# A change to a kernel

A Trainium2 kernel in raw Bass. Each change is traced through the code before it is run; then its result is given, and at the end why.

## The inputs

From the reference program:

~~~python
D_MODEL = 2048
BATCH = 1
SEQ = 512
DEPTH = 1
CHUNK = 64
Q_BLOCK = 128
HEAD_DIM = 128
N_FOX_HEADS = D_MODEL // (2 * HEAD_DIM)
N_RET_HEADS = D_MODEL // (2 * HEAD_DIM)
D_FOX = N_FOX_HEADS * HEAD_DIM
D_RET = N_RET_HEADS * HEAD_DIM
D_MIX = D_FOX + D_RET
D_IN = 3 * D_FOX + N_FOX_HEADS + 4 * D_RET
N_GROUPS = 4
EXPERTS_PER_GROUP = 8
N_EXPERTS = N_GROUPS * EXPERTS_PER_GROUP
TOP_K = 2
D_EXPERT = D_MODEL // 4
MOE_BLOCK = 128
ROPE_BASE = 10000.0
EPS = 1e-6
FORGET_BIAS_INIT = 3.0
kernel_name = "hybrid_fox_retention_hmoe_adaln"
_drawn_inputs = setup_inputs
def setup_inputs(seed: int = 0) -> dict:
    key = jax.random.key(seed)
    ks = jax.random.split(key, 20)
    L, D = DEPTH, D_MODEL
    nrm = jax.random.normal
    return {
        "x": nrm(ks[0], (BATCH, SEQ, D), jnp.float32),
        "c": nrm(ks[1], (BATCH, D), jnp.float32),
        "w_ada": nrm(ks[2], (L, D, 6 * D), jnp.float32) * D ** -0.5,
        "b_ada": 0.02 * nrm(ks[3], (L, 6 * D), jnp.float32),
        "norm1_w": 1.0 + 0.01 * nrm(ks[4], (L, D), jnp.float32),
        "w_in": nrm(ks[5], (L, D, D_IN), jnp.float32) * D ** -0.5,
        "forget_bias": FORGET_BIAS_INIT + 0.1 * nrm(ks[6], (L, N_FOX_HEADS), jnp.float32),
        "q_norm_w": 1.0 + 0.01 * nrm(ks[7], (L, HEAD_DIM), jnp.float32),
        "k_norm_w": 1.0 + 0.01 * nrm(ks[8], (L, HEAD_DIM), jnp.float32),
        "ret_norm_w": 1.0 + 0.01 * nrm(ks[9], (L, D_RET), jnp.float32),
        "w_out": nrm(ks[10], (L, D_MIX, D), jnp.float32) * D_MIX ** -0.5,
        "norm2_w": 1.0 + 0.01 * nrm(ks[11], (L, D), jnp.float32),
        "w_coarse": nrm(ks[12], (L, D, N_GROUPS), jnp.float32) * D ** -0.5,
        "b_coarse": 0.01 * nrm(ks[13], (L, N_GROUPS), jnp.float32),
        "w_fine": nrm(ks[14], (L, N_GROUPS, D, EXPERTS_PER_GROUP), jnp.float32) * D ** -0.5,
        "b_fine": 0.01 * nrm(ks[15], (L, N_GROUPS, EXPERTS_PER_GROUP), jnp.float32),
        "w1": nrm(ks[16], (L, N_EXPERTS, D, D_EXPERT), jnp.float32) * D ** -0.5,
        "w3": nrm(ks[17], (L, N_EXPERTS, D, D_EXPERT), jnp.float32) * D ** -0.5,
        "w2": nrm(ks[18], (L, N_EXPERTS, D_EXPERT, D), jnp.float32) * D_EXPERT ** -0.5,
    }
def setup_inputs(seed=0):
    import zlib
    import numpy as np
    out = dict(_drawn_inputs(seed))
    spreads = {}
    factors = {'norm1_w': 4.779,
     'forget_bias': 2.883,
     'q_norm_w': 5.334,
     'k_norm_w': 4.419,
     'ret_norm_w': 3.284,
     'norm2_w': 2.886,
     'b_coarse': 3.705,
     'b_fine': 6.961}
    for name, (base, spread) in spreads.items():
        noise = np.random.default_rng([zlib.crc32(name.encode()), seed]).standard_normal(out[name].shape)
        drawn = base * np.exp(spread * noise) if base else spread * noise
        out[name] = __import__('jax').numpy.asarray(drawn.astype(out[name].dtype))
    for name, factor in factors.items():
        out[name] = (out[name] * factor).astype(out[name].dtype)
    return out
~~~

## The kernel

This version passes the check below. Parts that the changes do not touch are left out, as marked.

~~~python
from contextlib import ExitStack
import numpy as np
import concourse.bass as bass
from concourse import mybir
from concourse.alu_op_type import AluOpType as ALU
F32 = mybir.dt.float32
F32R = mybir.dt.float32r
I32 = mybir.dt.int32
U32 = mybir.dt.uint32
ACT = mybir.ActivationFunctionType
AX = mybir.AxisListType
P = 128
D = 2048
S = 512
HD = 128
NH = 8
KT = D // P
TT = S // P
COLS = 512
HG = COLS // HD
D_IN = 3 * 1024 + NH + 4 * 1024
NG, EPG = 4, 8
NE = NG * EPG
DE = 512
FT = DE // P
EPS = 1e-6
BIG = 1.0e30
FOX_CHUNKS, RET_CHUNKS, GROUPS = 3, 4, 2
FOX_COL = (1024, 0, 2048)
FORGET_COL = 3072
RET_COL = (3080, 4104, 5128, 6152)
WC = KT // 2
WRING = 4
FOX_W, RET_W = FOX_CHUNKS * WC, RET_CHUNKS * WC
Z_RET = GROUPS * FOX_CHUNKS
Z_OUT = Z_RET + GROUPS * RET_CHUNKS
N_OUT = D // COLS
ADA = 1024
ADA0_GROUPS = 2 * D // ADA
ADA0_RING = 4
ADA_GROUPS = 2
ADA_BODY = ADA_GROUPS * KT
UNITS = HG * TT
SLOTS = 64
MAX_ITEMS = NE + (2 * S - 1) // SLOTS + 1
ITEM_PIECES = 12
RAW = 6
SPL = 4
Y_AFTER, UV_AFTER, SILU_AFTER, A_AFTER = 1, 8, 9, 10
NOWHERE = 8191
TABLE = MAX_ITEMS + 2
# ... lines 52 to 61 left out
    pair = np.concatenate([np.eye(SLOTS), np.eye(SLOTS)]).astype(np.float32)
# ... lines 63 to 81 left out
    def __init__(self, eng, sem, base):
        self.eng, self.sem, self.base, self.n = eng, sem, base, 0
    def __call__(self, ins):
        self.n += 1
        ins.then_inc(self.sem, 1)
        self.eng.wait_ge(self.sem, self.base + self.n)
def hybrid_block(nc, A, out):
    ctx = ExitStack()
    with ctx:
        size = 212832
        ctx.enter_context(nc.sbuf_tensor("arena", [P, size // 4], F32))
        origin = 16512
        def at(name, shape, dtype, offset):
            n = 4 * int(np.prod(shape[1:]))
            assert offset % 32 == 0 and offset + n <= size, (name, offset, n)
            return nc.alloc_sbuf_tensor_at(name, shape, dtype, offset=origin + offset)
        def dram(name, shape, dtype=F32):
            return nc.dram_tensor(name, shape, dtype, kind="Internal").ap()
        def sem(name):
            return ctx.enter_context(nc.semaphore(name))
        psum = ctx.enter_context(nc.psum_tensor("psum", [P, 8, 512], F32))
# ... lines 103 to 127 left out
        x1 = at("x1", [P, TT, D], F32, B0)
# ... lines 129 to 154 left out
        ada0_raw = at("ada0_raw", [P, ADA0_RING, 2 * ADA], F32, B0)
        ada0_acc = at("ada0_acc", [P, 2, ADA], F32, B0 + 32768)
        x_st = at("x_st", [P, 2, D], F32, B0 + 49152)
        vec_rows = at("vec_rows", [P, P], F32, B0 + 69632)
        head_rows = at("head_rows", [10, P], F32, B0 + 70144)
        c_tmp = at("c_tmp", [P, KT], F32, B0 + 70656)
        g1_row = at("g1_row", [P, 2, COLS], F32, 49152)
        mod_rows_sb = at("mod_rows_sb", [64, P], F32, 57344)
        mix_tmp = at("mix_tmp", [P, COLS], F32, 55552)
        ss2 = at("ss2", [P, TT, N_OUT], F32, 57856)
        sq2 = at("sq2", [P, COLS], F32, 58368)
        R0 = 163680
        m_raw = at("m_raw", [P, RAW, D], F32, R0)
        scale2 = at("scale2", [P, D], F32, R0 + 4 * 8192)
        shift2 = at("shift2", [P, D], F32, R0 + 5 * 8192)
        m_hi = at("m_hi", [P, SPL, D], F32R, 0)
        m_lo = at("m_lo", [P, SPL, D], F32R, 32768)
        pair = at("pair", [P, SLOTS], F32, 65536)
# ... lines 173 to 185 left out
        y_sb = at("y_sb", [SLOTS, D], F32, 100352)
        strict = at("strict", [P, P], F32, C0 + 512)
        ones2 = at("ones2", [P, P], F32, C0 + 1024)
        iota = at("iota", [P, SLOTS], F32, C0 + 1536)
        route_b = at("route_b", [P, NG + NE], F32, C0 + 1792)
        entry = at("entry", [P, 2, 2 * TT], F32, C0 + 1952)
        route_w = at("route_w", [P, KT, NG + NE], F32, 53248)
        h2 = at("h2", [P, 3, D], F32, 67584)
        h2T = at("h2T", [P, 2, KT, P], F32, 94208)
        where = [110592]
        def small_buffer(name, shape, dtype=F32):
            offset = where[0]
            where[0] += (4 * int(np.prod(shape[1:])) + 31) // 32 * 32
            return at(name, shape, dtype, offset)
# ... lines 200 to 240 left out
        mod_flat = mod_dram.rearrange("a b -> (a b)")
# ... lines 242 to 308 left out
        ot_out = sem("ot_out")
        mod_ready = sem("mod_ready")
        modT_done = sem("modT_done")
        modT_out = sem("modT_out")
        mod_stored = sem("mod_stored")
        o_in = [sem(f"o_in{i}") for i in range(3)]
        x_again = sem("x_again")
        g1_in = [sem(f"g1_in{i}") for i in range(2)]
        mix_out = sem("mix_out")
        x1_ready = sem("x1_ready")
        x1_square = sem("x1_square")
        r2_ready = sem("r2_ready")
        row2_in = sem("row2_in")
        route_in = sem("route_in")
        h2_ready = sem("h2_ready")
        h2_stored = [sem(f"h2_stored{i}") for i in range(3)]
        ms2_ready = sem("ms2_ready")
        h2T_done = sem("h2T_done")
        h2T_out = sem("h2T_out")
        logit_done = sem("logit_done")
        logitT_done = sem("logitT_done")
# ... lines 330 to 360 left out
        y0_scaled = sem("y0_scaled")
        fin_ready = sem("fin_ready")
        fin_stored = [sem(f"fin_stored{i}") for i in range(2)]
        block = ctx.enter_context(nc.Block())
        HEAD_CONSTS = 8
        ATTN_CONSTS = 3
        ROUTE_CONSTS = 11
        def extra_pieces(c):
            return 2 if c % 3 == 2 else 1
        def hold(eng, semaphore, value):
            eng.wait_ge(semaphore, value)
            eng.sem_inc(held, 1)
        def wait_z(eng, z, t):
            if t < TT - 1:
                eng.wait_ge(z_done, (TT - 1) * z + t + 1)
            else:
                eng.wait_ge(w_used, WRING + WC * (z + 1))
        def head_out(k):
            if k < 10:
                return o_back[:, k, :]
            return o_back2[:, k - 10, :] if k < 12 else ret_out[:, k - 12, :]
        @block.sync
        def _(sp):
            with sp.Fori(0, ADA0_GROUPS) as g:
                for n in range(KT // 2):
                    hold(sp, ada0_used, KT * g + 2 * n + 2)
                    sp.dma_start(ada0_raw[:, n % ADA0_RING, :].rearrange("p (k n) -> p k n", k=2),
                                 w_ada[:, 2 * n:2 * n + 2, bass.ds(ADA * g, ADA)]).then_inc(ada0_in[n % ADA0_RING], 16)
            def load_w(src, col, c, w0):
                hold(sp, w_split, w0 + c + 1)
                k = 2 * (c % WC)
                sp.dma_start(w_raw[:, c % WRING, :].rearrange("p (k n) -> p k n", k=2),
                             src[:, k:k + 2, bass.ds(col, COLS)]).then_inc(w_in_sem[c % WRING], 16)
            def load_ada(j, a0, group0):
                hold(sp, ada_used, a0 + j + 1)
                sp.dma_start(ada_raw[:, j % 2, :],
                             w_ada[:, j % KT, bass.ds(2 * D + ADA * (group0 + j // KT), ADA)]).then_inc(ada_in[j % 2], 16)
            with sp.Fori(0, GROUPS) as g:
                j = 0
# ... lines 400 to 417 left out
            def load_item(i, e):
                for c in range(ITEM_PIECES):
                    hold(sp, m_split, ITEM_PIECES * i + c + 1)
                    if c < 8:
                        src = (w1, w3)[c % 2][e, :, 4 * DE * (c // 2):4 * DE * (c // 2 + 1)]
                    else:
                        src = w2[e, :, c - 8, :]
                    sp.dma_start(m_raw[:, c % RAW, :], src).then_inc(m_in[c % RAW], 16)
# ... lines 426 to 438 left out
        def _(pool):
# ... lines 440 to 458 left out
            def inverse_root(src, dst, n, count):
                chain(pool.tensor_scalar(dst, src, 1.0 / count, EPS, ALU.mult, ALU.add))
                return pool.tensor_tensor(dst, dst, minus_half[:, 0:n], ALU.pow)
# ... lines 462 to 472 left out
            with pool.Fori(0, GROUPS) as g:
# ... lines 474 to 478 left out
                hold(pool, o_out, 1 + HG * g + HG)
                pool.dma_start(o_dram[bass.ds(HG * g, HG)].rearrange("k p s -> p k s"), o_stage[:, :, :]).then_inc(o_stored, 16)
                hold(pool, o_stored, 16 * (g + 1))
                pool.sem_inc(stage_free, 1)
            links = links + 2 * GROUPS
            pool.wait_ge(o_out, 1 + HG * GROUPS)
            with pool.Fori(0, GROUPS) as g:
# ... lines 486 to 488 left out
                body = Chain(pool, pool_chain, links + HG * g)
                for h in range(HG):
                    hold(pool, sq_ready, 2 * GROUPS + HG * g + h + 1)
                    cols = slice(TT * h, TT * (h + 1))
                    body(pool.tensor_scalar(rstd[:, cols], ssq[:, cols], 1.0 / HD, EPS, ALU.mult, ALU.add))
                    pool.tensor_tensor(rstd[:, cols], rstd[:, cols], minus_half[:, 0:TT], ALU.pow).then_inc(rs_ready, 1)
                hold(pool, ot_out, HG * g + HG)
                pool.dma_start(o_dram[bass.ds(NH + HG * g, HG)].rearrange("k p s -> p k s"), ret_out[:, :, :]).then_inc(o_stored, 16)
            links = links + HG * GROUPS
            chain = Chain(pool, pool_chain, links)
            pool.wait_ge(modT_out, 1)
            pool.dma_start(mod_dram, mod_rows_sb[:, :]).then_inc(mod_stored, 16)
            pool.wait_ge(mod_stored, 16)
            pool.wait_ge(act_split, 2 * KT)
            pool.wait_ge(o_stored, 16 * (GROUPS + GROUPS))
            for t in range(TT):
                pool.dma_start(x1[:, t, :], x_rows[t]).then_inc(x_again, 16)
            pool.dma_start(shift2[:, :], mod_flat[D:2 * D].partition_broadcast(P)).then_inc(row2_in, 16)
            pool.dma_start(scale2[:, :], mod_flat[2 * D:3 * D].partition_broadcast(P)).then_inc(row2_in, 16)
            pool.memset(ones2[:, :], 1.0).then_inc(consts_set, 1)
            pool.dma_start(route_w[:, :, 0:NG], A["w_coarse"].rearrange("l (p k) g -> (l p) k g", k=KT)).then_inc(route_in, 16)
            for gr in range(NG):
                pool.dma_start(route_w[:, :, NG + EPG * gr:NG + EPG * (gr + 1)],
                               A["w_fine"][0, gr].rearrange("(p k) e -> p k e", k=KT)).then_inc(route_in, 16)
            pool.dma_start(route_b[:, 0:NG], A["b_coarse"].to_broadcast([P, NG])).then_inc(route_in, 16)
            pool.dma_start(route_b[:, NG:], A["b_fine"].rearrange("l g e -> l (g e)").to_broadcast([P, NE])).then_inc(route_in, 16)
            for table_of, name in ((strict[:, :], "strict"), (iota[:, :], "iota"), (entry[:, :, :], "entry")):
                pool.dma_start(table_of, A[name]).then_inc(route_in, 16)
            with pool.Fori(0, N_OUT // 2) as m:
                for s in range(2):
                    hold(pool, mix_out, TT * (2 * m + s) + 1)
                    pool.dma_start(g1_row[:, s, :],
                                   mod_flat[bass.ds(COLS * (2 * m + s), COLS)].partition_broadcast(P)).then_inc(g1_in[s], 16)
            pool.wait_ge(ms2_ready, 1)
            chain(pool.tensor_scalar(ms2[:, :], ms2[:, :], 1.0 / D, EPS, ALU.mult, ALU.add))
            pool.tensor_tensor(r2[:, :], ms2[:, :], minus_half[:, 0:TT], ALU.pow).then_inc(r2_ready, 1)
            pool.dma_start(pair[:, :], A["pair"]).then_inc(route_in, 16)
            for t in range(TT):
                pool.wait_ge(h2_ready, t + 1)
                pool.dma_start(h2_dram[P * t:P * (t + 1), :], h2[:, t % 3, :]).then_inc(h2_stored[t % 3], 16)
            for n in range(3):
                pool.wait_ge(h2_stored[n], 32 if n == 0 else 16)
            pool.wait_ge(h2T_done, 4 * TT)
# ... lines 532 to 536 left out
            def gather():
                pool.indirect_dma_start(out=xg[:, :], out_offset=None, in_=h2_dram,
                                        in_offset=bass.IndirectOffsetOnAxis(ap=idx_in[:, 0:1], axis=0),
                                        bounds_check=S - 1, oob_is_err=False).then_inc(xg_in, 16)
# ... lines 541 to 544 left out
            def scatter(column, n):
                pool.tensor_copy(idx_out[:, :], table[:, 1, bass.ds(column, 1)]).then_inc(idx_ready, 1)
                hold(pool, idx_ready, n)
                hold(pool, y_ready, column + 2)
                pool.indirect_dma_start(out=y_dram, out_offset=bass.IndirectOffsetOnAxis(ap=idx_out[:, 0:1], axis=0),
                                        in_=y_sb[:, :], in_offset=None,
                                        bounds_check=2 * S - 1, oob_is_err=False).then_inc(y_scattered, 16)
                hold(pool, y_scattered, 16 * column + 16)
            with pool.Fori(0, items) as i:
                hold(pool, xgT_done, 2 * i + 2)
                hold(pool, xg_in, 16 * i + 16)
                pool.tensor_copy(idx_in[:, :], table[:, 0, bass.ds(i + 2, 1)]).then_inc(idx_ready, 1)
                hold(pool, idx_ready, 2 * i + 2)
                gather()
# ... lines 559 to 564 left out
            hold(pool, xgT_done, 2 * items + 2)
            pool.dma_start(g2_row[:, :], mod_flat[3 * D:4 * D].partition_broadcast(P)).then_inc(g2_in, 16)
            for t in range(2):
                pool.dma_start(y_in[:, t, :, :], y_rows[t]).then_inc(y_back[t], 16)
# ... lines 569 to 576 left out
        def _(act):
# ... lines 578 to 581 left out
            for t in range(TT):
                act.wait_ge(x_in[t % 2], 16 * (t // 2 + 1))
                if t > 0:
                    act.wait_ge(x_square, t)
                act.activation(square_out[:, :], x_st[:, t % 2, :], ACT.Square, accum_out=ssq[:, t:t + 1]).then_inc(x_square, 1)
                if t > 0:
                    for q in range(4):
# ... lines 589 to 602 left out
            act.activation(f_e[:, :], f_e[:, :], ACT.Ln, bias=ones[0:NH, :]).then_inc(f_log, 1)
            def round_w(c, w0, r0):
                act.wait_ge(w_in_sem[c % WRING], 16 * (r0 + c // WRING + 1))
                act.wait_ge(w_used, w0 + c + 1)
                act.activation(w_hi[:, c % WRING, :], w_raw[:, c % WRING, :], ACT.Copy).then_inc(w_rounded, 1)
            def take_z(dst, z):
                for t in range(TT):
                    wait_z(act, z, t)
                    act.activation(dst[:, t, :], psum[:, t, :], ACT.Copy).then_inc(z_out, 1)
            def take_heads(dst, n, h, scale):
                act.wait_ge(tr_done, n + 1)
                act.activation(dst[:, h, :], psum[:, 6 + h % 2, :], ACT.Copy, scale=scale).then_inc(tr_out, 1)
# ... lines 615 to 628 left out
            act.sem_inc(z_out, TT)
            act.sem_inc(tr_out, 2)
            act.sem_inc(s_exp, 2)
            act.sem_inc(pt_out, 2)
            act.sem_inc(o_out, 1)
            act.sem_inc(rv_out, 2)
            with act.Fori(0, GROUPS) as g:
                z0 = FOX_CHUNKS * g
                for c in range(FOX_W):
                    round_w(c, FOX_W * g, FOX_W // WRING * g)
                    if c == 9:
                        take_z(zst, z0)
                    if 13 <= c <= 16:
# ... lines 642 to 658 left out
            with act.Fori(0, GROUPS) as g:
# ... lines 660 to 690 left out
                for h in range(HG):
                    act.wait_ge(ot_done, HG * g + h + 1)
                    act.activation(ret_out[:, h, :], psum[:, 4 + h, :], ACT.Copy,
                                   scale=head_cols[:, bass.ds(2 + HG * g + h, 1)]).then_inc(ot_out, 1)
            act.wait_ge(modT_done, 1)
            act.activation(mod_rows_sb[:, :], psum[0:64, 5, 0:P], ACT.Copy).then_inc(modT_out, 1)
            for k in range(KT):
                if k in (0, 5, 10):
                    act.wait_ge(o_in[k // 5], 16)
                if k == 12:
                    act.wait_ge(ot_out, HG * GROUPS)
                act.activation(act_hi[:, k, :], head_out(k), ACT.Copy).then_inc(act_rounded, 1)
            w_first = GROUPS * (FOX_W + RET_W)
            def square_x1(n):
                for t in range(TT):
                    act.wait_ge(x1_ready, TT * n + t + 1)
                    act.wait_ge(x1_square, TT * n + t + 1)
                    act.activation(sq2[:, :], x1[:, t, bass.ds(COLS * n, COLS)], ACT.Square,
                                   accum_out=ss2[:, t, bass.ds(n, 1)]).then_inc(x1_square, 1)
            act.sem_inc(x1_square, 1)
            with act.Fori(0, N_OUT // 2) as m:
                for c in range(2 * WC):
                    round_w(c, w_first + 2 * WC * m, w_first // WRING + 2 * WC // WRING * m)
                    if c == WC + 1:
                        square_x1(2 * m)
                square_x1(2 * m + 1)
            def take_logitT(t):
                act.wait_ge(logitT_done, t + 1)
                if t >= 2:
                    act.wait_ge(logit_done, t - 1)
                act.activation(logitT[:, t % 2, :], psum[0:NG + NE, 4, 0:P], ACT.Copy).then_inc(logitT_out, 1)
            for t in range(TT):
                if t > 0:
# ... lines 724 to 730 left out
            def round_x(half, n):
                act.wait_ge(xgT_done, n + 1)
                act.activation(xT[:, 8 * half:8 * half + 8, 0, :], psum[:, 6, :].rearrange("p (k s) -> p k s", s=SLOTS), ACT.Copy).then_inc(xT_rounded, 1)
# ... lines 734 to 739 left out
            def take_y_low(i):
                act.wait_ge(m_used, SPL + ITEM_PIECES * i)
                act.wait_ge(y_ready, i + 1)
                act.activation(y_low[:, :].rearrange("p (b n) -> p b n", b=4), psum[SLOTS:P, 0:4, :], ACT.Copy).then_inc(y_low_out, 1)
# ... lines 744 to 768 left out
        def _(dve):
# ... lines 770 to 782 left out
            with dve.Fori(0, ADA0_GROUPS // 2) as m:
                for a in range(2):
                    for k in range(KT):
# ... lines 786 to 796 left out
                        if k == 3:
                            dve.wait_ge(x_rstd, 2 * m + a + 1)
                            dve.tensor_scalar(x_st[:, a, :], x_st[:, a, :], rstd[:, bass.ds(2 * m + a, 1)], None, ALU.mult).then_inc(x_normed, 1)
            def scale_h(k):
                dve.tensor_scalar(act32[:, k, :], act32[:, k, :], mod_cols[:, 16 + k:17 + k], mod_cols[:, k:k + 1],
                                  ALU.mult, ALU.add).then_inc(h_scaled, 1)
# ... lines 803 to 830 left out
            def split_w(c, w0):
                dve.wait_ge(w_rounded, w0 + c + 1)
                dve.tensor_tensor(w_lo[:, c % WRING, :], w_raw[:, c % WRING, :], w_hi[:, c % WRING, :].bitcast(F32),
                                  ALU.subtract).then_inc(w_split, 1)
            def sum_ada(j, a0, r0):
                dve.wait_ge(ada_in[j % 2], r0 + 16 * (j // 2 + 1))
                dve.wait_ge(ada_used, a0 + j + 2)
                dve.scalar_tensor_tensor(ada_acc[:, :], ada_raw[:, j % 2, :], c_cols[:, j % KT:j % KT + 1], ada_acc[:, :],
                                         ALU.mult, ALU.add).then_inc(ada_used, 1)
            def take_ada(group, bank, chain):
                dve.wait_ge(ada_sum, group + 1)
                at8 = bass.ds(32 + 8 * group, 8)
                dve.tensor_tensor(mod_cols[:, at8], psum[:, bank, 0:8], vec_cols[:, at8], ALU.add).then_inc(ada_taken, 1)
                chain(dve.memset(ada_acc[:, :], 0.0))
            def square_heads(z, chain):
                dve.wait_ge(z_out, TT * z + 2 * TT)
                for t in range(TT):
                    chain(dve.tensor_tensor(sq[:, :], zst[:, t, :], zst[:, t, :], ALU.mult))
                    r = dve.tensor_reduce(ssq[:, HG * t:HG * t + HG], sq[:, :].rearrange("p (h d) -> p h d", d=HD), AX.X, ALU.add)
                    if t < TT - 1:
                        chain(r)
                r.then_inc(sq_ready, 1)
            def norm_heads(n):
                dve.wait_ge(rs_ready, n + 1)
                zv = zst[:, :, :].rearrange("p t (h d) -> p (t h) d", d=HD)
                dve.tensor_tensor(zv, zv, rstd[:, :].unsqueeze(2).broadcast_to([P, KT, HD]), ALU.mult).then_inc(z_normed, 1)
            def attention_dve(p, g, chain):
                for u in (2 * p, 2 * p + 1):
                    n = P * (u % TT + 1)
                    dve.wait_ge(s_done, UNITS * g + u + 1)
                    dve.tensor_reduce(row_max[:, u % 2:u % 2 + 1], psum[:, 4 + u % 2, 0:n], AX.X, ALU.max, negate=True).then_inc(s_max, 1)
                for u in (2 * p, 2 * p + 1):
                    n = P * (u % TT + 1)
                    dve.wait_ge(s_exp, 2 + UNITS * g + u + 1)
                    chain(dve.reciprocal(row_inv[:, u % 2:u % 2 + 1], row_sum[:, u % 2:u % 2 + 1]))
                    dve.tensor_scalar(probs[:, u % 2, 0:n], probs[:, u % 2, 0:n], row_inv[:, u % 2:u % 2 + 1], None,
                                      ALU.mult).then_inc(p_normed, 1)
            links = chain.n
            per_body = 2 * (2 * TT - 1) + UNITS + ADA_GROUPS
            with dve.Fori(0, GROUPS) as g:
                body = Chain(dve, dve_chain, links + per_body * g)
                z0 = FOX_CHUNKS * g
                dve.tensor_copy(head_sel[:, :], one_head[:, bass.ds(HG * P * g, HG * P)]).then_inc(sel_ready, 1)
                j = 0
                for c in range(FOX_W):
# ... lines 876 to 893 left out
            def rotate(z, chain):
                dve.wait_ge(z_out, TT * z + 2 * TT)
                zh = zst[:, :, :].rearrange("p t (h c d) -> p t h c d", h=HG, c=2)
                cos, sin = (rot_tab[:, n, :, :].unsqueeze(2).broadcast_to([P, TT, HG, HD // 2]) for n in range(2))
                z1, z2, r1, r2_ = zh[:, :, :, 0, :], zh[:, :, :, 1, :], rot[:, :, :, 0, :], rot[:, :, :, 1, :]
                dve.tensor_tensor(r1, z1, cos, ALU.mult)
                chain(dve.tensor_tensor(r2_, z1, sin, ALU.mult))
                chain(dve.tensor_tensor(z1, z2, sin, ALU.mult))
                chain(dve.tensor_tensor(z2, z2, cos, ALU.mult))
                chain(dve.tensor_tensor(r1, r1, z1, ALU.subtract))
                dve.tensor_tensor(r2_, r2_, z2, ALU.add).then_inc(z_normed, 1)
            def decay_scores(u, g):
                h, jt = u // TT, u % TT
                n = S - P * jt
                if jt == 0:
                    dve.wait_ge(decay_in[h % 2], 32 * g + 16 * (h // 2) + 16)
                dve.wait_ge(st_done, UNITS * g + u + 1)
                start = (0, 512, 896, 1152)[jt]
                dve.tensor_tensor(pT[:, h, start:start + n], psum[:, 4 + u % 2, 0:n], decay[:, h % 2, 0:n], ALU.mult).then_inc(st_out, 1)
                if jt == TT - 1:
                    dve.wait_ge(st_out, 2 + UNITS * g + u + 1)
                    dve.sem_inc(decay_used, 1)
            def norm_retention(h, g, chain):
                dve.wait_ge(rv_out, 2 + HG * g + h + 1)
                ov = o_sb[:, h, :, :]
                chain(dve.tensor_tensor(sq[:, :], ov.rearrange("p t d -> p (t d)"), ov.rearrange("p t d -> p (t d)"), ALU.mult))
                cols = slice(TT * h, TT * (h + 1))
                dve.tensor_reduce(ssq[:, cols], sq[:, :].rearrange("p (t d) -> p t d", d=HD), AX.X, ALU.add).then_inc(sq_ready, 1)
                dve.wait_ge(rs_ready, 2 * GROUPS + HG * g + h + 1)
                chain(dve.tensor_tensor(ov, ov, rstd[:, cols].unsqueeze(2).broadcast_to([P, TT, HD]), ALU.mult))
# ... lines 924 to 952 left out
                    dve.tensor_tensor(ov, ov, zst[:, tiles, :].rearrange("p t (h d) -> p t h d", h=HG), ALU.mult).then_inc(o_gated, 1)
                assert body.n == per_body, body.n
            links += per_body * GROUPS
            chain = Chain(dve, dve_chain, links)
            dve.wait_ge(ada_taken, 2 * ADA_GROUPS * GROUPS)
            dve.scalar_tensor_tensor(mod_cols[:, 64:80], mod_cols[:, 64:80], 1.0, vec_cols[:, 112:128], ALU.add, ALU.mult).then_inc(mod_ready, 1)
            for k in range(KT):
                dve.wait_ge(act_rounded, KT + k + 1)
                dve.tensor_tensor(act_lo[:, k, :], head_out(k), act_hi[:, k, :].bitcast(F32), ALU.subtract).then_inc(act_split, 1)
            w_first = GROUPS * (FOX_W + RET_W)
            def add_mix(n, s, m):
                dve.wait_ge(g1_in[s], 16 * m + 16)
                dve.wait_ge(x_again, 16 * TT)
                for t in range(TT):
                    wait_z(dve, Z_OUT + n, t)
                    dve.tensor_tensor(mix_tmp[:, :], psum[:, t, :], g1_row[:, s, :], ALU.mult).then_inc(mix_out, 1)
                    dve.wait_ge(mix_out, TT + TT * n + t + 1)
                    x1c = x1[:, t, bass.ds(COLS * n, COLS)]
                    dve.tensor_tensor(x1c, x1c, mix_tmp[:, :], ALU.add).then_inc(x1_ready, 1)
                    dve.wait_ge(x1_ready, TT * n + t + 1)
            dve.sem_inc(mix_out, TT)
            with dve.Fori(0, N_OUT // 2) as m:
                for c in range(2 * WC):
                    split_w(c, w_first + 2 * WC * m)
                    if c == WC + 1:
                        add_mix(2 * m, 0, m)
                add_mix(2 * m + 1, 1, m)
            dve.sem_inc(m_split, 4)
            dve.wait_ge(x1_square, 1 + TT * N_OUT)
            dve.tensor_reduce(ms2[:, :], ss2[:, :, :], AX.X, ALU.add).then_inc(ms2_ready, 1)
            dve.wait_ge(r2_ready, 1)
            dve.wait_ge(row2_in, 32)
            for t in range(TT):
# ... lines 986 to 994 left out
            dve.sem_inc(m_split, 2)
            dve.wait_ge(route_in, 16 * ROUTE_CONSTS)
            chain(dve.memset(coarse8[:, :], -BIG))
            for t in range(TT):
                dve.wait_ge(logit_done, t + 1)
                dve.tensor_tensor(logit[:, t, :], psum[:, 6 + t % 2, 0:NG + NE], route_b[:, :], ALU.add).then_inc(logit_taken, 1)
                dve.wait_ge(logit_taken, t + 1)
                chain(dve.tensor_copy(coarse8[:, 0:NG], logit[:, t, 0:NG]))
# ... lines 1003 to 1068 left out
            def split_x(half, n):
                dve.wait_ge(xT_rounded, n + 1)
                ks = slice(8 * half, 8 * half + 8)
                dve.tensor_tensor(xT[:, ks, 1, :], psum[:, 6, :].rearrange("p (k s) -> p k s", s=SLOTS), xT[:, ks, 0, :].bitcast(F32),
                                  ALU.subtract).then_inc(xT_split, 1)
# ... lines 1074 to 1076 left out
            def add_y(i):
                dve.wait_ge(y_low_out, i + 1)
                dve.wait_ge(y_free, i + 1)
                dve.tensor_tensor(y_sb[:, :].rearrange("p (b n) -> p b n", b=4), psum[0:SLOTS, 0:4, :],
                                  y_low[:, :].rearrange("p (b n) -> p b n", b=4), ALU.add).then_inc(y_ready, 1)
# ... lines 1082 to 1112 left out
        def _(pe):
# ... lines 1114 to 1138 left out
            def project(k, z, w0, c, free):
                if k % 2 == 0:
                    pe.wait_ge(w_split, WRING + w0 + c + 1)
                half = slice(COLS * (k % 2), COLS * (k % 2 + 1))
                wh, wl = w_hi[:, c % WRING, half], w_lo[:, c % WRING, half]
# ... lines 1144 to 1154 left out
            def transpose_heads(n, h, src):
                pe.wait_ge(tr_out, n + 1)
                for t in range(TT):
                    m = pe.transpose(psum[:, 6 + h % 2, P * t:P * (t + 1)], src(t), ident[:, :])
                m.then_inc(tr_done, 1)
            def sum_groups(group, bank):
                pe.wait_ge(ada_used, 2 + KT * (group + 1))
                for j in range(8):
                    m = mm(psum[:, bank, j:j + 1], ada_acc[:, P * j:P * (j + 1)], ones[:, :], start=True, stop=True)
                m.then_inc(ada_sum, 1)
            def attention_scores(p, g):
                for u in (2 * p, 2 * p + 1):
                    h, i = u // TT, u % TT
                    n = P * (i + 1)
                    pe.wait_ge(s_exp, UNITS * g + u + 1)
                    o = psum[:, 4 + u % 2, 0:n]
                    mm(o, qT[:, h, P * i:P * (i + 1)], kT[:, h, 0:n], start=True, stop=False)
                    mm(o, head_sel[:, P * h:P * (h + 1)], neg_cum[:, 0:n], start=False, stop=False)
                    mm(psum[:, 4 + u % 2, P * i:n], ident[:, :], causal[:, :], start=False, stop=True).then_inc(s_done, 1)
            def attention_transpose(p, g):
                for u in (2 * p, 2 * p + 1):
                    pe.wait_ge(p_normed, UNITS * g + u + 1)
                    pe.wait_ge(pt_out, UNITS * g + u + 1)
                    for j in range(u % TT + 1):
                        m = pe.transpose(psum[:, 6 + u % 2, P * j:P * (j + 1)], probs[:, u % 2, P * j:P * (j + 1)], ident[:, :])
                    m.then_inc(pt_done, 1)
# ... lines 1181 to 1186 left out
                    def free(t):
                        pe.wait_ge(z_out, TT * z + t + 1)
# ... lines 1189 to 1226 left out
            with pe.Fori(0, GROUPS) as g:
                for c in range(RET_W):
                    z = Z_RET + RET_CHUNKS * g + c // WC
                    def free(t):
                        pe.wait_ge(z_out, TT * z + t + 1)
                    for k in (2 * (c % WC), 2 * (c % WC) + 1):
                        step = KT * (c // WC) + k
                        project(k, z, GROUPS * FOX_W + RET_W * g, c, free)
                        if 24 <= step <= 30 and step % 2 == 0:
                            h = (step - 24) // 2
                            if h == 0:
                                pe.wait_ge(z_normed, 4 + 2 * g + 1)
                            transpose_heads(16 + 8 * g + h, h, lambda t: rot[:, t, h, :, :].rearrange("p c d -> p (c d)"))
                        if step == 31:
                            sum_groups(ADA_GROUPS * (GROUPS + g), 5)
                        if 36 <= step <= 39:
                            h = step - 36
                            if h == 0:
                                pe.wait_ge(z_normed, 4 + 2 * g + 2)
# ... lines 1246 to 1270 left out
                    pe.wait_ge(o_gated, 2 * g + n + 1)
                    for h in range(HG):
                        for t in (2 * n, 2 * n + 1):
                            m = pe.transpose(psum[:, 4 + h, P * t:P * (t + 1)], o_sb[:, h, t, :], ident[:, :])
                        if n == 1:
                            m.then_inc(ot_done, 1)
                pe.wait_ge(ot_out, HG * g + HG)
            pe.wait_ge(mod_ready, 1)
            pe.transpose(psum[0:64, 5, 0:P], mod_cols[:, 32:96], ident[:, :]).then_inc(modT_done, 1)
            pe.wait_ge(z_out, TT + TT * Z_OUT)
            w_first = GROUPS * (FOX_W + RET_W)
            with pe.Fori(0, N_OUT // 2) as m2:
                for c in range(2 * WC):
                    n = 2 * m2 + c // WC
                    def free(t):
                        pe.wait_ge(mix_out, TT * n + t + 1)
                    for k in (2 * (c % WC), 2 * (c % WC) + 1):
                        pe.wait_ge(act_split, KT + k + 1)
                        project(k, Z_OUT + n, w_first + 2 * WC * m2, c, free)
            pe.wait_ge(mix_out, TT + TT * N_OUT)
            def logits_back(t):
                pe.wait_ge(logitT_out, t + 1)
                if t >= 2:
                    pe.wait_ge(logit_taken, t - 1)
                pe.transpose(psum[:, 6 + t % 2, 0:NG + NE], logitT[:, t % 2, :], ident[0:NG + NE, 0:NG + NE]).then_inc(logit_done, 1)
            def ranks(t):
                pe.wait_ge(member_ready, t + 1)
                for t2 in range(t + 1):
                    mm(psum[:, 5, NE * t:NE * (t + 1)], strict[:, :] if t2 == t else ones2[:, :], member[:, t2, :],
                       start=t2 == 0, stop=t2 == t)
            pe.wait_ge(route_in, 16 * (ROUTE_CONSTS - 1))
            pe.wait_ge(consts_set, 4)
            for t in range(TT):
                pe.wait_ge(h2_ready, t + 1)
                for q in range(4):
                    if t > 0:
                        pe.wait_ge(h2T_out, 4 * (t - 1) + q + 1)
# ... lines 1308 to 1330 left out
            def transpose_rows(half, n):
                if n is not None:
                    hold(pe, xT_split, n)
                for j in range(8):
                    k = 8 * half + j
                    m = pe.transpose(psum[:, 6, SLOTS * j:SLOTS * (j + 1)], xg[:, P * k:P * (k + 1)], ident[0:SLOTS, 0:SLOTS])
                m.then_inc(xgT_done, 1)
            pe.wait_ge(items_ready, 2)
            items = pe.value_load(n_items[0:1, 0:1], min_val=NE, max_val=MAX_ITEMS)
            pe.sem_inc(m_used, SPL)
            pe.wait_ge(xg_in, 16)
            pe.wait_ge(table_ready, 1)
            transpose_rows(0, None)
            transpose_rows(1, 1)
            with pe.Fori(0, items) as i:
                pe.wait_ge(xT_split, 2 * i + 2)
                pe.wait_ge(uv_out, i + 1)
# ... lines 1348 to 1376 left out
_INS = ["x", "c", "w_ada", "b_ada", "norm1_w", "w_in", "forget_bias", "q_norm_w", "k_norm_w", "ret_norm_w", "w_out",
        "norm2_w", "w_coarse", "b_coarse", "w_fine", "b_fine", "w1", "w3", "w2"]
def kernel(**inputs):
# ... lines 1380 to 1382 left out
    arrays, A = {}, {}
    for name, a in [(n, inputs[n]) for n in _INS] + list(constants().items()):
        a = np.ascontiguousarray(a)
        arrays[f"in_{name}"] = a
        A[name] = nc.dram_tensor(f"in_{name}", a.shape, mybir.dt.from_np(a.dtype), kind="ExternalInput").ap()
    out = nc.dram_tensor("out", (1, S, D), F32, kind="ExternalOutput").ap()
# ... lines 1389 to 1392 left out
~~~

## The check

Each version is built for the chip and then run in the instruction-level simulator with its race detector on. The run must end, and the outputs must be finite and agree with the reference within bounds. A version can fail by a data race, a semaphore race, a deadlock, NaN or inf, wrong values, a read of memory that it has not written, or a refusal by the build. The simulator fills memory that was never written with NaN and refuses most reads of bytes that still belong to an earlier tile. The race detector takes semaphore waits and drains, with what follows from them, as order. Queue order serves between TensorE's matmuls and transposes, except in the row-tile case below; on another engine it does not order a compute instruction's write after an earlier compute instruction's read, whatever the distance. It also counts as data races, when nothing orders them, two engines on one PSUM bank and 32-partition quadrant, reads included; two matmuls from different row tiles of one tiling mode into one bank and quadrant; and two Pool instructions in which different Q7 cores both read or both write the same 16 partitions, the cores being counted from each operand's start partition. A wait on an engine's compute instruction covers its earlier compute instructions. Most reads of SBUF or PSUM bytes last written under another tensor's name are refused, padding included.

## Change 1, to the kernel above

~~~diff
--- before.py
+++ after.py
@@ -158,11 +158,9 @@
         vec_rows = at("vec_rows", [P, P], F32, B0 + 69632)
         head_rows = at("head_rows", [10, P], F32, B0 + 70144)
         c_tmp = at("c_tmp", [P, KT], F32, B0 + 70656)
-        g1_row = at("g1_row", [P, 2, COLS], F32, 49152)
+        g1_row = at("g1_row", [P, D], F32, 49152)
         mod_rows_sb = at("mod_rows_sb", [64, P], F32, 57344)
-        mix_tmp = at("mix_tmp", [P, COLS], F32, 55552)
         ss2 = at("ss2", [P, TT, N_OUT], F32, 57856)
-        sq2 = at("sq2", [P, COLS], F32, 58368)
         R0 = 163680
         m_raw = at("m_raw", [P, RAW, D], F32, R0)
         scale2 = at("scale2", [P, D], F32, R0 + 4 * 8192)
@@ -189,7 +187,7 @@
         iota = at("iota", [P, SLOTS], F32, C0 + 1536)
         route_b = at("route_b", [P, NG + NE], F32, C0 + 1792)
         entry = at("entry", [P, 2, 2 * TT], F32, C0 + 1952)
-        route_w = at("route_w", [P, KT, NG + NE], F32, 53248)
+        route_w = at("route_w", [P, KT, NG + NE], F32, 57920)
         h2 = at("h2", [P, 3, D], F32, 67584)
         h2T = at("h2T", [P, 2, KT, P], F32, 94208)
         where = [110592]
@@ -313,7 +311,7 @@
         mod_stored = sem("mod_stored")
         o_in = [sem(f"o_in{i}") for i in range(3)]
         x_again = sem("x_again")
-        g1_in = [sem(f"g1_in{i}") for i in range(2)]
+        g1_in = sem("g1_in")
         mix_out = sem("mix_out")
         x1_ready = sem("x1_ready")
         x1_square = sem("x1_square")
@@ -492,7 +490,7 @@
                     cols = slice(TT * h, TT * (h + 1))
                     body(pool.tensor_scalar(rstd[:, cols], ssq[:, cols], 1.0 / HD, EPS, ALU.mult, ALU.add))
                     pool.tensor_tensor(rstd[:, cols], rstd[:, cols], minus_half[:, 0:TT], ALU.pow).then_inc(rs_ready, 1)
-                hold(pool, ot_out, HG * g + HG)
+                hold(pool, ot_out, 1 + HG * g + HG)
                 pool.dma_start(o_dram[bass.ds(NH + HG * g, HG)].rearrange("k p s -> p k s"), ret_out[:, :, :]).then_inc(o_stored, 16)
             links = links + HG * GROUPS
             chain = Chain(pool, pool_chain, links)
@@ -505,6 +503,7 @@
                 pool.dma_start(x1[:, t, :], x_rows[t]).then_inc(x_again, 16)
             pool.dma_start(shift2[:, :], mod_flat[D:2 * D].partition_broadcast(P)).then_inc(row2_in, 16)
             pool.dma_start(scale2[:, :], mod_flat[2 * D:3 * D].partition_broadcast(P)).then_inc(row2_in, 16)
+            pool.dma_start(g1_row[:, :], mod_flat[0:D].partition_broadcast(P)).then_inc(g1_in, 16)
             pool.memset(ones2[:, :], 1.0).then_inc(consts_set, 1)
             pool.dma_start(route_w[:, :, 0:NG], A["w_coarse"].rearrange("l (p k) g -> (l p) k g", k=KT)).then_inc(route_in, 16)
             for gr in range(NG):
@@ -514,11 +513,6 @@
             pool.dma_start(route_b[:, NG:], A["b_fine"].rearrange("l g e -> l (g e)").to_broadcast([P, NE])).then_inc(route_in, 16)
             for table_of, name in ((strict[:, :], "strict"), (iota[:, :], "iota"), (entry[:, :, :], "entry")):
                 pool.dma_start(table_of, A[name]).then_inc(route_in, 16)
-            with pool.Fori(0, N_OUT // 2) as m:
-                for s in range(2):
-                    hold(pool, mix_out, TT * (2 * m + s) + 1)
-                    pool.dma_start(g1_row[:, s, :],
-                                   mod_flat[bass.ds(COLS * (2 * m + s), COLS)].partition_broadcast(P)).then_inc(g1_in[s], 16)
             pool.wait_ge(ms2_ready, 1)
             chain(pool.tensor_scalar(ms2[:, :], ms2[:, :], 1.0 / D, EPS, ALU.mult, ALU.add))
             pool.tensor_tensor(r2[:, :], ms2[:, :], minus_half[:, 0:TT], ALU.pow).then_inc(r2_ready, 1)
@@ -632,6 +626,7 @@
             act.sem_inc(pt_out, 2)
             act.sem_inc(o_out, 1)
             act.sem_inc(rv_out, 2)
+            act.sem_inc(ot_out, 1)
             with act.Fori(0, GROUPS) as g:
                 z0 = FOX_CHUNKS * g
                 for c in range(FOX_W):
@@ -694,26 +689,30 @@
                                    scale=head_cols[:, bass.ds(2 + HG * g + h, 1)]).then_inc(ot_out, 1)
             act.wait_ge(modT_done, 1)
             act.activation(mod_rows_sb[:, :], psum[0:64, 5, 0:P], ACT.Copy).then_inc(modT_out, 1)
+            w_first = GROUPS * (FOX_W + RET_W)
             for k in range(KT):
+                if k % 4 == 0:
+                    round_w(k // 4, w_first, w_first // WRING)
                 if k in (0, 5, 10):
                     act.wait_ge(o_in[k // 5], 16)
                 if k == 12:
-                    act.wait_ge(ot_out, HG * GROUPS)
+                    act.wait_ge(ot_out, 1 + HG * GROUPS)
                 act.activation(act_hi[:, k, :], head_out(k), ACT.Copy).then_inc(act_rounded, 1)
-            w_first = GROUPS * (FOX_W + RET_W)
+            for c in range(WRING, WC):
+                round_w(c, w_first, w_first // WRING)
             def square_x1(n):
                 for t in range(TT):
-                    act.wait_ge(x1_ready, TT * n + t + 1)
+                    act.wait_ge(x1_ready, 2 + TT * n + t + 1)
                     act.wait_ge(x1_square, TT * n + t + 1)
-                    act.activation(sq2[:, :], x1[:, t, bass.ds(COLS * n, COLS)], ACT.Square,
+                    act.activation(psum[:, 5, :], x1[:, t, bass.ds(COLS * n, COLS)], ACT.Square,
                                    accum_out=ss2[:, t, bass.ds(n, 1)]).then_inc(x1_square, 1)
             act.sem_inc(x1_square, 1)
-            with act.Fori(0, N_OUT // 2) as m:
-                for c in range(2 * WC):
-                    round_w(c, w_first + 2 * WC * m, w_first // WRING + 2 * WC // WRING * m)
-                    if c == WC + 1:
-                        square_x1(2 * m)
-                square_x1(2 * m + 1)
+            with act.Fori(0, N_OUT - 1) as n:
+                for c in range(WC):
+                    round_w(c, w_first + WC + WC * n, w_first // WRING + WC // WRING + WC // WRING * n)
+                    if c == 2:
+                        square_x1(n)
+            square_x1(N_OUT - 1)
             def take_logitT(t):
                 act.wait_ge(logitT_done, t + 1)
                 if t >= 2:
@@ -956,27 +955,32 @@
             chain = Chain(dve, dve_chain, links)
             dve.wait_ge(ada_taken, 2 * ADA_GROUPS * GROUPS)
             dve.scalar_tensor_tensor(mod_cols[:, 64:80], mod_cols[:, 64:80], 1.0, vec_cols[:, 112:128], ALU.add, ALU.mult).then_inc(mod_ready, 1)
+            dve.sem_inc(mix_out, TT)
+            dve.sem_inc(x1_ready, 2)
+            w_first = GROUPS * (FOX_W + RET_W)
             for k in range(KT):
+                if k % 4 == 0:
+                    split_w(k // 4, w_first)
                 dve.wait_ge(act_rounded, KT + k + 1)
                 dve.tensor_tensor(act_lo[:, k, :], head_out(k), act_hi[:, k, :].bitcast(F32), ALU.subtract).then_inc(act_split, 1)
-            w_first = GROUPS * (FOX_W + RET_W)
-            def add_mix(n, s, m):
-                dve.wait_ge(g1_in[s], 16 * m + 16)
+            for c in range(WRING, WC):
+                split_w(c, w_first)
+            def add_mix(n):
+                dve.wait_ge(g1_in, 16)
                 dve.wait_ge(x_again, 16 * TT)
+                cols = bass.ds(COLS * n, COLS)
                 for t in range(TT):
                     wait_z(dve, Z_OUT + n, t)
-                    dve.tensor_tensor(mix_tmp[:, :], psum[:, t, :], g1_row[:, s, :], ALU.mult).then_inc(mix_out, 1)
+                    dve.wait_ge(x1_ready, TT * n + t + 1)
+                    dve.tensor_tensor(psum[:, 6 + t % 2, :], psum[:, t, :], g1_row[:, cols], ALU.mult).then_inc(mix_out, 1)
                     dve.wait_ge(mix_out, TT + TT * n + t + 1)
-                    x1c = x1[:, t, bass.ds(COLS * n, COLS)]
-                    dve.tensor_tensor(x1c, x1c, mix_tmp[:, :], ALU.add).then_inc(x1_ready, 1)
-                    dve.wait_ge(x1_ready, TT * n + t + 1)
-            dve.sem_inc(mix_out, TT)
-            with dve.Fori(0, N_OUT // 2) as m:
-                for c in range(2 * WC):
-                    split_w(c, w_first + 2 * WC * m)
-                    if c == WC + 1:
-                        add_mix(2 * m, 0, m)
-                add_mix(2 * m + 1, 1, m)
+                    dve.tensor_tensor(x1[:, t, cols], x1[:, t, cols], psum[:, 6 + t % 2, :], ALU.add).then_inc(x1_ready, 1)
+            with dve.Fori(0, N_OUT - 1) as n:
+                for c in range(WC):
+                    split_w(c, w_first + WC + WC * n)
+                    if c == 2:
+                        add_mix(n)
+            add_mix(N_OUT - 1)
             dve.sem_inc(m_split, 4)
             dve.wait_ge(x1_square, 1 + TT * N_OUT)
             dve.tensor_reduce(ms2[:, :], ss2[:, :, :], AX.X, ALU.add).then_inc(ms2_ready, 1)
@@ -1236,6 +1240,7 @@
                             h = (step - 24) // 2
                             if h == 0:
                                 pe.wait_ge(z_normed, 4 + 2 * g + 1)
+                                pe.wait_ge(ot_out, HG * g + 1)
                             transpose_heads(16 + 8 * g + h, h, lambda t: rot[:, t, h, :, :].rearrange("p c d -> p (c d)"))
                         if step == 31:
                             sum_groups(ADA_GROUPS * (GROUPS + g), 5)
@@ -1274,8 +1279,8 @@
                             m = pe.transpose(psum[:, 4 + h, P * t:P * (t + 1)], o_sb[:, h, t, :], ident[:, :])
                         if n == 1:
                             m.then_inc(ot_done, 1)
-                pe.wait_ge(ot_out, HG * g + HG)
             pe.wait_ge(mod_ready, 1)
+            pe.wait_ge(ot_out, 1 + HG * GROUPS)
             pe.transpose(psum[0:64, 5, 0:P], mod_cols[:, 32:96], ident[:, :]).then_inc(modT_done, 1)
             pe.wait_ge(z_out, TT + TT * Z_OUT)
             w_first = GROUPS * (FOX_W + RET_W)
~~~

### Trace

**1. Hunks, in order.**
- `g1_row` becomes [P, D] at 49152; `mix_tmp` and `sq2` go.
- `route_w` moves from 53248 to 57920.
- `g1_in` becomes one semaphore.
- Pool's hold on `ot_out` gains 1.
- One `g1_row` DMA is added after `scale2`, and the four chunk loads with their `mix_out` holds go.
- ACT seeds `ot_out` with 1.
- ACT interleaves `round_w` 0..3 with the `act_hi` loop and rounds 4..7 after it. Squares go to PSUM bank 5, and the main loop runs 3 trips of 8 chunks.
- DVE seeds `mix_out` and `x1_ready` (+2) earlier, interleaves `split_w` likewise, and puts the mix product in bank 6 or 7.
- PE waits `ot_out` at step 24 instead of at the end of the group, and once more before the `mod` transpose.

**2. Bytes.** `g1_row` is 2048·4 = 8192, so 49152..57344. `mod_rows_sb` is 57344..57856 and `ss2` (64 bytes) is 57856..57920. `route_w` is 16·36·4 = 2304, so 57920..60224. 57920 = 32·1810, so the alignment assert holds. These four do not overlap. The old code already wrote nearly all of this span in the same phase; 57920..58368 is new, and the buffers of lines 103 to 154 are left out. `m_lo` covers 32768..65536 and so reaches `route_w`, as it reached the old place in another slot. Its writers lie in the left-out expert part.

**3. Are earlier users of those bytes finished when Pool loads them?** Before the new DMA Pool has `wait_ge(modT_out, 1)`, `wait_ge(mod_stored, 16)`, `wait_ge(act_split, 2 * KT)` and `wait_ge(o_stored, ...)`. The last `act_split` covers every earlier DVE instruction, including the `head_out` reads. DVE had waited for `act_rounded` 2·KT, which covers ACT. `modT_out` follows PE's transpose and so covers PE's attention work. The span is therefore free of earlier engine accesses. `mod_stored` also orders the DRAM read `mod_flat[0:D]`, the first quarter of 64·128 = 8192 = 4·D.

**4. `route_w` contents.** One DMA writes columns 0:4 and four write 8 each, so all 36 are written under its name. `route_in` still receives 1+4+2+3+1 = 11 increments. No other printed line writes 57920..60224 between these loads and the logits.

**5. `ot_out`.** The seed is 1 and each group adds 4, giving 5 and 9. Pool waits 5, then 9; ACT waits 9 at k = 12; PE waits 9 before the `mod` transpose. At step 24 PE waits 1 for g = 0 (the seed) and 5 for g = 1, when all four copies of group 0 are done. Could PE touch banks 4..7 earlier in group 1? The printed body runs `project` into banks 0..3, then begins its extras at `24 <= step`. Banks 6 and 7 come first there, bank 5 at step 31. Lines 1246 to 1270 are partly unseen, but the printed order of extras ascends. ACT's copies of group 0 need only `ot_done`, already issued by PE, so no cycle arises.

**6. First out-projection chunks.** w_first = 2·(24+32) = 112, and 112/4 = 28. `round_w(0)` waits for its slot's 29th load and `w_used` 113, chunk 108 used. `round_w(3)` needs 116, chunk 111 used. DVE's `split_w(0)` waits `w_rounded` 113. ACT's order is round 0, heads 0..3, round 1, and so on, and DVE's order matches. `w_hi` slot reuse is covered by `w_used`; `w_lo` follows it through `w_rounded`.
Chunk 116 loads at `w_split` 117 (chunk 112 split), and its rounding needs `w_used` 117, chunk 112 used. PE needs only `act_split` KT+1 and KT+2 for that chunk, which ACT and DVE have already passed. No cycle follows. The loads on the sync queue are in left-out lines; nothing printed ties chunks 112..115 to the head rounding.

**7. Could early `w_hi` or `w_lo` writes strike head buffers?** The old `round_w(0)` was held only by `w_in_sem` and `w_used`, not by DVE's head reads, so an alias would already have been unordered. That closes it for printed behaviour.

**8. Main loop.** Trip n rounds chunks 120+8n+c and waits 16·(30+2n+c//4+1), which matches chunk//4 + 1. Trips 0..2 end at chunk 143, the last of 32. At c = 2 DVE does `add_mix(n)`: for n = 0, t = 3 it needs `w_used` 4+8·15 = 124, chunk 119 used. Chunks 120..122 are split before that and need `w_used` up to 123 only. PE then needs `mix_out` 4+t+1 for n = 1, supplied by the products. ACT's square 0 follows `x1_ready`. The final `add_mix(3)` needs 4+8·18 = 148 = 144+4, which is reached.

**9. Banks 6 and 7.** Let i = 4n+t. The product waits `x1_ready` ≥ i+1. With seed 2 this means i−1 adds are done, so add i−2, the last reader of this bank, is done. The add waits `mix_out` ≥ 4+i+1, its own product. Each instruction has one PSUM input and one SBUF input, with fp32 output; the Trainium skill's PSUM page permits at most one PSUM tensor input on VectorE. Earlier ACT reads of these banks precede `act_rounded`, and PE's earlier writes precede `z_done`. DVE's own older accesses are covered by `act_split`, Pool and `x_again`.

**10. Bank 5.** ACT read bank 5 for `mod_rows_sb`, and later writes it with Square. Is the write ordered after that read? Pool waits `modT_out`, loads `x1`, DVE waits `x_again`, and ACT waits `x1_ready` 3: closed. Successive squares wait `x1_square` i+1, the previous one done. `x1_ready` ≥ 2+i+1 is exactly add i.

**11. PE after the projection.** `mix_out` 20 does not cover the last DVE add reading bank 7, nor the last square. PE's next PSUM write comes after `h2_ready`, though. That follows `x1_square` 17 on DVE, and each square waited for its add. Thus banks 5, 6 and 7 are quiet. The same wait replaces the removed `x1_ready` wait for later reads of `x1`.

**12. Early seeds.** `mix_out` = 4 before the head loop lets PE start banks 0..3, but PE first waits `z_out` 60 and `act_split`. All increments of `mix_out` and `x1_ready` come from DVE in order; `ot_out` from ACT.

**13. Weighing.** No printed line yields a fault. The riskiest new access is PE's last stage against DVE's final bank 7 read, closed by `h2_ready` behind `x1_square`. The remaining doubt is the left-out allocations and sync order. The forecast is a pass.

Verdict before the run: it passes the check (chance of passing: 86 in 100).

### Result

The version failed with a semaphore race.

~~~text
SemaphoreRace: Pool (I-1885) increments semaphore 191:route_in from 160 to 176 and is not ordered after PE (I-8260)'s wait for it >= 160, which can be met by Pool (I-1871) (incremented it to 16), Pool (I-1872) (incremented it to 32), Pool (I-1873) (incremented it to 48), Pool (I-1874) (incremented it to 64), Pool (I-1875) (incremented it to 80), Pool (I-1876) (incremented it to 96), Pool (I-1877) (incremented it to 112), Pool (I-1878) (incremented it to 128), Pool (I-1879) (incremented it to 144), Pool (I-1880) (incremented it to 160) and also by Pool (I-1872) (incremented it to 32), Pool (I-1873) (incremented it to 48), Pool (I-1874) (incremented it to 64), Pool (I-1875) (incremented it to 80), Pool (I-1876) (incremented it to 96), Pool (I-1877) (incremented it to 112), Pool (I-1878) (incremented it to 128), Pool (I-1879) (incremented it to 144), Pool (I-1880) (incremented it to 160) an
~~~

## Trying a fix

Pool's ten route DMAs (I-1871 to I-1880) raise `route_in` to 160, which PE (I-8260) awaits through `pe.wait_ge(route_in, 16 * (ROUTE_CONSTS - 1))`. The `pair` DMA (I-1885) adds the eleventh increment, to 176. The message is cut after its second list of increments. Between the ten and `pair`, Pool's only wait on another engine is for `ms2_ready`, which implies neither PE's wait nor the ten completions. Formerly four `g1_row` DMAs followed the route loads, and DVE's waits on them led to `ms2_ready`; that likely carried the order. The change moved the `g1_row` load ahead of the route loads and removed the four. A repair can order the eleventh increment after the ten, or after PE's wait. A Pool wait for 160 before `pair` does this by completion, not by queue position, and keeps the single load. The printed waits on `g1_in`, `row2_in` and `x_again` are for full totals.

~~~diff
--- before.py
+++ after.py
@@ -517,4 +517,5 @@
             chain(pool.tensor_scalar(ms2[:, :], ms2[:, :], 1.0 / D, EPS, ALU.mult, ALU.add))
             pool.tensor_tensor(r2[:, :], ms2[:, :], minus_half[:, 0:TT], ALU.pow).then_inc(r2_ready, 1)
+            pool.wait_ge(route_in, 16 * (ROUTE_CONSTS - 1))
             pool.dma_start(pair[:, :], A["pair"]).then_inc(route_in, 16)
             for t in range(TT):
~~~

Exactly ten increments of 16 precede the new wait, so it ends at 160 and the increment to 176 follows all that PE counted. DVE's wait for 176 still gets its eleventh. No deadlock arises, since the ten DMAs are already issued and need nothing later from Pool. No bytes or counts change. The remaining risk is a fault that the first one hid, in left-out allocations or in the new bank uses; a pass is more likely. Chance of passing: 86 in 100.

The patched version passed the check.

The pass confirms the missing order. The wait for 160 before the `pair` load cures the fault, since the eleventh increment now follows the ten that PE counted; the patched version was not run on a chip. It holds back the `pair` load, and what Pool issues after it, until the ten route loads have landed, and keeps the single `g1_row` load. The account of the old order stays likely, for no run tested it alone.

## Why change 1 failed

The deciding rule is settled from the check's source: where DMAs raise one semaphore, an increment that a `wait_ge` did not count must be ordered after the wait, or after the increments that the wait counted. Before the change the second held, likely through DVE's `g1_in[s]` waits on the chunk loads behind the ten, and from there through `x1_ready`, `x1_square` and `ms2_ready`.

By the Trainium skill's DMA page, in-flight DMAs sharing a semaphore can meet a wait before the earlier data lands, so a chip could read stale `route_w` in the failing version (not run; `pair` is issued only after `ms2_ready`, by when the ten have most likely landed). The same page says that on SWDGE, from which Pool issues these loads, all 16 engines post the increment, and that each such increment is a strongly ordered write that lands only after the earlier writes of its engine. This fits the old cover: the full count of a later chunk load also covered the ten loads before it. The `pair` load had no such wait between itself and the ten in the failing version.

The trace in hindsight. Step 13's "No printed line yields a fault" is false. The gap opened at step 4: its count, "1+4+2+3+1 = 11 increments", is right, but it did not ask who waits for a partial count of them.

Step 1 listed the removed "four chunk loads with their `mix_out` holds", but no later step asked what those loads ordered besides `g1_row`. Setting their old place, after the `route_in` loads and before `pool.wait_ge(ms2_ready, 1)`, against the new DMA's place ahead of them would have shown the lost chain, which the patched version replaces with a direct wait.

Step 12 examined only the semaphores whose seeds changed. The arithmetic of steps 6, 8 and 9 recounts correctly.

To carry over. When a change moves or deletes a DMA and the wait on it, check every `wait_ge` for less than the full count of a semaphore that DMAs raise: something must still order either that wait, or the increments that it counts, before each increment that it does not count.
